# A change to a kernel

A Trainium2 kernel in raw Bass. Each change is traced through the code before it is run; then its result is given, and at the end why.

## The inputs

From the reference program:

~~~python
D_MODEL = 1024
BATCH = 1
SEQ = 1024
DEPTH = 1
DEC_BATCH = 8
DEC_SEQ = 1
PAST_LEN = 8192
PAGE_SIZE = 128
D_ATTN = D_MODEL // 2
D_CONV = D_MODEL // 2
N_HEADS = 8
HEAD_DIM = D_ATTN // N_HEADS
N_KV_HEADS = N_HEADS
N_IDX_HEADS = 8
IDX_DIM = 64
TOPK_MAX = 256
CONV_W = 31
N_BUCKETS = 32
MAX_DISTANCE = 128
Q_BLOCK = 128
EPS = 1e-6
D_IN_PROJ = 2 * D_ATTN + 2 * N_KV_HEADS * HEAD_DIM + N_IDX_HEADS * IDX_DIM + IDX_DIM + N_IDX_HEADS + 3 * D_CONV
kernel_name = "hymba_dsa_conformer_decode_step"
_drawn_inputs = setup_inputs
def setup_inputs(seed: int = 0) -> dict:
    key = jax.random.key(seed)
    ks = jax.random.split(key, 20)
    n_pages = PAST_LEN // PAGE_SIZE
    n_phys = (DEC_BATCH * n_pages * 5) // 4
    nrm = jax.random.normal
    f32 = jnp.float32
    x_prompt = nrm(ks[0], (BATCH, SEQ, D_MODEL), f32)
    x_sample = nrm(ks[1], (DEC_BATCH, DEC_SEQ, D_MODEL), f32)
    cache_k = nrm(ks[2], (DEPTH, n_phys, PAGE_SIZE, N_KV_HEADS, HEAD_DIM), f32)
    cache_v = nrm(ks[3], (DEPTH, n_phys, PAGE_SIZE, N_KV_HEADS, HEAD_DIM), f32)
    cache_k_idx = nrm(ks[4], (DEPTH, n_phys, PAGE_SIZE, IDX_DIM), f32)
    state_conv = 0.5 * nrm(ks[5], (DEPTH, DEC_BATCH, CONV_W - 1, D_CONV), f32)
    page_table = jax.random.permutation(ks[6], n_phys)[:DEC_BATCH * n_pages].reshape(DEC_BATCH, n_pages).astype(jnp.int32)
    rel_bias = 0.5 * nrm(ks[7], (N_BUCKETS, N_HEADS), f32)
    norm_g = 1.0 + 0.05 * nrm(ks[8], (DEPTH, D_MODEL), f32)
    w_in = nrm(ks[9], (DEPTH, D_MODEL, D_IN_PROJ), f32) * (D_MODEL ** -0.5)
    q_norm_g = 1.0 + 0.05 * nrm(ks[10], (DEPTH, HEAD_DIM), f32)
    k_norm_g = 1.0 + 0.05 * nrm(ks[11], (DEPTH, HEAD_DIM), f32)
    dw_w = nrm(ks[12], (DEPTH, CONV_W, D_CONV), f32) * (CONV_W ** -0.5)
    dw_b = 0.02 * nrm(ks[13], (DEPTH, D_CONV), f32)
    ln_g = 1.0 + 0.05 * nrm(ks[14], (DEPTH, D_CONV), f32)
    ln_b = 0.02 * nrm(ks[15], (DEPTH, D_CONV), f32)
    w_out = nrm(ks[16], (DEPTH, D_ATTN + D_CONV, D_MODEL), f32) * ((D_ATTN + D_CONV) ** -0.5)
    return {'x_prompt': x_prompt, 'x_sample': x_sample, 'cache_k': cache_k, 'cache_v': cache_v,
            'cache_k_idx': cache_k_idx, 'state_conv': state_conv, 'page_table': page_table,
            'rel_bias': rel_bias, 'norm_g': norm_g, 'w_in': w_in, 'q_norm_g': q_norm_g,
            'k_norm_g': k_norm_g, 'dw_w': dw_w, 'dw_b': dw_b, 'ln_g': ln_g, 'ln_b': ln_b,
            'w_out': w_out}
def setup_inputs(seed=0):
    import zlib
    import numpy as np
    out = dict(_drawn_inputs(seed))
    spreads = {}
    factors = {'rel_bias': 3.054, 'q_norm_g': 8.0, 'dw_b': 5.588, 'ln_g': 3.714, 'ln_b': 8.0}
    for name, (base, spread) in spreads.items():
        noise = np.random.default_rng([zlib.crc32(name.encode()), seed]).standard_normal(out[name].shape)
        drawn = base * np.exp(spread * noise) if base else spread * noise
        out[name] = jnp.asarray(drawn.astype(out[name].dtype))
    for name, factor in factors.items():
        out[name] = (out[name] * factor).astype(out[name].dtype)
    return out
~~~

## The kernel

This version passes the check below. Parts that the changes do not touch are left out, as marked.

~~~python
import concourse.bass as bass
from concourse import mybir
F32 = mybir.dt.float32
BF16 = mybir.dt.bfloat16
U16 = mybir.dt.uint16
U32 = mybir.dt.uint32
I32 = mybir.dt.int32
ALU = mybir.AluOpType
ACT = mybir.ActivationFunctionType
AXX = mybir.AxisListType.X
P = 128
D = 1024
KC = D // P
SEQ = 1024
NT = SEQ // P
NB = 8
ROWS = SEQ + NB
H = 8
HD = 64
DA = H * HD
TOPK = 256
PAST = 8192
PAGE = 128
# ... lines 24 to 26 left out
CW = 31
# ... lines 28 to 31 left out
BAND = 2 * P
FW = 3 * P
# ... lines 34 to 91 left out
class PsumPlan:
    def __init__(self, nc, units):
        self.units = units
        self.fs = {u: nc.alloc_semaphore(f"psum_full_{u}") for u in units}
        self.ds = {u: nc.alloc_semaphore(f"psum_drained_{u}") for u in units}
# ... lines 97 to 99 left out
        before = [(self.ds[u], self.n[u]) for u in self.units if self.n[u] and self.units[u] & self.units[unit]]
# ... lines 101 to 103 left out
    def full(self, tag):
        u, n = self.at[tag]
        return self.fs[u], n
    def drained(self, tag):
        u, n = self.at[tag]
        return self.ds[u], n
    def fill_sem(self, tag):
        return self.fs[self.at[tag][0]]
    def drain_sem(self, tag):
        return self.ds[self.at[tag][0]]
def build(nc, offs, x_prompt, x_sample, cache_k, cache_v, cache_ki, state_conv, page_table, rel_bias, norm_g,
# ... lines 115 to 117 left out
    scd = nc.dram_tensor("decode_scores", [NB * PAST], F32, kind="Internal").ap()
    tpd = nc.dram_tensor("bias_rows", [H, P * FW], F32, kind="Internal").ap()
# ... lines 120 to 129 left out
    def sb(name, shape, dt, off=None):
        return nc.alloc_sbuf_tensor_at(name, shape, dt, offset=region(nbytes(shape, dt)) if off is None else off)
# ... lines 132 to 134 left out
    rV = region(NT * 512 * 4)
# ... lines 136 to 138 left out
    rSC = region(4480 * 4)
    rKI = region(SEQ * 4)
    rTP = region(H * BAND * 4)
    rKV = region(8256)
# ... lines 143 to 153 left out
    qiT = sb("qiT", [P, 4, SEQ], F32, rQI)
# ... lines 155 to 157 left out
    kiN = sb("kiN", [P, NT, 2, HD], F32, rGC + 4096)
# ... lines 159 to 162 left out
    rows34 = sb("rows34", [CW + 3, 512], F32, rGC + 14080)
    kiS = sb("kiS", [NB, HD], F32, rGC + 16128)
# ... lines 165 to 167 left out
    mk = sb("mk", [P, 2, 512], F32, rGC + 8192)
    stN = sb("stN", [120, 2, 512], F32, rGC + 8192)
# ... lines 170 to 177 stand in the diff
    selnew = sb("selnew", [NB, P], F32, rSC + 1536)
    SC = sb("SC", [P, 4480], F32, rSC)
    kiT = sb("kiT", [P, SEQ], F32, rKI)
    TP = sb("TP", [P, H, BAND], F32, rTP)
    zN = sb("zN", [P, 2, 512], F32, rKV)
    nsq = sb("nsq", [P, 512], F32, rKV + 4096)
    ulast = sb("ulast", [CW - 1, 512], F32, rKV)
    unew = sb("unew", [NB, 512], F32, rKV + 4096)
    xs = sb("xs", [NB, D], F32, rKV)
    eqm = sb("eqm", [P, SEQ], BF16, rKV)
    junk = sb("junk", [P, SEQ], BF16, rKV + 4096)
# ... lines 189 to 207 left out
    def sk(name, shape, dt):
        o = kat[0]
        kat[0] += (nbytes(shape, dt) + 31) // 32 * 32
# ... lines 211 to 217 stand in the diff
    mcum = sb("mcum", [P, SEQ], U16, rQZ)
    rSD = region((SEG + 1) * 4)
# ... lines 220 to 226 left out
    ident = const("ident")
# ... lines 228 to 236 left out
    wI = sb("wI", [P, NT, 8], F32)
# ... lines 238 to 260 left out
    ix = sk("ix", [P, 8, 16], F32)
# ... lines 262 to 277 left out
    def sc(i):
        a = sum((j + 1) * P for j in range(2, i))
        return SC[:, a:a + (i + 1) * P]
    ps = nc.alloc_psum_tensor("ps", [P, 8, 512], F32)
# ... lines 282 to 284 left out
    plan = PsumPlan(nc, units)
    bank = {u: min(b) for u, b in units.items()}
    def pt(tag):
        return ps[:, bank[plan.at[tag][0]], :]
    def pair_of(tag, n):
        b = bank[plan.at[tag][0]]
        return ps[:, b:b + 2, :].rearrange("p b n -> p (b n)")[:, 0:n]
    sem = nc.alloc_semaphore
# ... lines 293 to 310 left out
    tp_out = sem("tp_out")
    tp_in = sem("tp_in")
# ... lines 313 to 316 left out
    ct_used = sem("ct_used")
    cleared = sem("cleared")
    qb_ready = sem("qb_ready")
    wb_ready = sem("wb_ready")
    snew_ready = sem("snew_ready")
# ... lines 322 to 328 stand in the diff
    cand_ready = sem("cand_ready")
    act_counted = sem("act_counted")
    pool_step = sem("pool_step")
# ... lines 332 to 335 left out
    u_done = sem("u_done")
# ... lines 337 to 358 left out
    ROW_GROUPS = ["qi", "v"]
    THIRD = ROWS // 3
    PIECES = 12
    QI_PIECES = [2, 5, 8, 11, 0, 1, 3, 4, 6, 7, 9, 10]
    def piece_rows(m):
        a = m % 3 * THIRD
# ... lines 365 to 371 stand in the diff
    DVE_BLOCKS = (5, 3)
    NA = len(ACT_BLOCKS)
    DVE_CHUNKS = [0, 1, 2, 3]
    NTAP = len(DVE_CHUNKS) * CW
# ... lines 376 to 379 left out
    V_AT = [42, 46, 50, 54]
    Y = [(t, half) for t in list(range(NT - 1, 0, -1)) + [NT, 0] for half in range(2)]
# ... lines 382 to 391 stand in the diff
    block.__enter__()
    @block.tensor
    def _(pe):
        seen = {}
        def wait(s, v):
            if seen.get(s.name, 0) < v:
                seen[s.name] = v
                pe.wait_ge(s, v)
        def begin(tag, unit):
            for s, v in plan.take(tag, unit):
                wait(s, v)
            return pt(tag)
        def mm(out, lhsT, rhs, start=True, stop=True):
            return nc.tensor.matmul(out, lhsT, rhs, start=start, stop=stop)
# ... lines 406 to 408 left out
        for t in range(NT):
            wait(x_normed, t + 1)
            for half in range(2):
# ... lines 412 to 414 left out
                last.then_inc(plan.fill_sem(("xt", t, half)), 1)
        wait(x_normed, NT + 1)
        o = begin(("xt", NT, 0), "b4")
        for k in range(KC):
            last = tr(o[:, k * NB:(k + 1) * NB], xs[:, k * P:(k + 1) * P], NB)
        last.then_inc(plan.fill_sem(("xt", NT, 0)), 1)
        wait(chan_in, 16 * 4)
        o = begin("chw", "b5")
        for c in range(4):
# ... lines 424 to 439 stand in the diff
            gi = ORDER.index(g)
            wait(w_in_sem[gi % 2], 16 * (gi // 2 + 1))
            c, a = m // 3, m % 3 * THIRD
            o = begin(("zt", g, m), f"b{ring[0] % 4}")
            ring[0] += 1
            for k in range(KC):
                last = mm(o[:, 0:THIRD], W[:, gi % 2, k, c * P:(c + 1) * P], xT[:, k, a:a + THIRD], k == 0, k == KC - 1)
            last.then_inc(plan.fill_sem(("zt", g, m)), 1)
        def back_to_rows(g):
            for m in range(2, PIECES, 3):
                wait(*plan.drained(("zt", g, m)))
# ... lines 451 to 454 left out
            last.then_inc(plan.fill_sem(("z", g, NT)), 1)
        def ki_transpose(t):
            wait(*plan.drained(("z", "kw", t)))
            o = begin(("kt", t), f"b{4 + t % 2}")
            tr(o[:, 0:P], kiN[:, t, :, :].rearrange("p a d -> p (a d)")).then_inc(plan.fill_sem(("kt", t)), 1)
# ... lines 460 to 466 left out
        mm(o[0:H, 0:FW], rb[0:NBK, 0:H], oneh[:, :]).then_inc(plan.fill_sem("tp"), 1)
        def last_rows(c):
            wait(u_done, 3 * c + 3)
            o = begin("cp", "b6") if c == 0 else pt("cp")
            last = tr(o[0:CW - 1, c * P:(c + 1) * P], uT[:, c, SEQ:SEQ + CW - 1])
            last.then_inc(plan.fill_sem("cp") if c == 3 else last_rows_read, 1)
# ... lines 473 to 478 left out
        def index_operands():
# ... lines 480 to 487 left out
            last.then_inc(plan.fill_sem("Qb"), 1)
            wait(wb_ready, 1)
            o = begin("Wb", "b5")
            mm(o[:, 0:16], wrep[:].rearrange("b a h -> b (a h)"), const("selpb", NB)).then_inc(plan.fill_sem("Wb"), 1)
        def own_score():
            wait(snew_ready, 1)
            o = begin("sn", "b6")
            mm(o[:, 0:1], selnew[:, :], sn[:, 8:9]).then_inc(plan.fill_sem("sn"), 1)
        for j, m in enumerate(QI_PIECES):
            transposed("qi", m)
            if j == 1:
                last_rows(3)
            if j == 4:
                back_to_rows("qi")
            if j == 5:
                wait(made["decode_u"], 1)
                o = begin("urow", "b7")
                for c in range(4):
                    last = tr(o[0:NB, c * P:(c + 1) * P], sT[:, 1, c, :])
# ... lines 507 to 514 stand in the diff
            o = begin(("dw", n), "b7")
# ... lines 516 to 522 stand in the diff
                src = ct[:, ch % 4].rearrange("p (j d c) -> p d j c", d=2, c=32)
# ... lines 524 to 551 stand in the diff
            transposed("gc", m)
        def equal_before():
            wait(made["equals_counted"], 1)
            o = begin("eqoff", "b6")
            mm(o[:, 0:1], const("strict"), dC[:, SEG:SEG + 1]).then_inc(plan.fill_sem("eqoff"), 1)
        def chosen_before():
            wait(made["chosen_counted"], 1)
            o = begin("off", "b7")
            mm(o[:, 0:1], const("strict"), dC[:, SEG:SEG + 1]).then_inc(plan.fill_sem("off"), 1)
        def rank_row(s):
# ... lines 562 to 565 left out
            mm(o[:, :], OH[r:r + 32, b % 2, tl * P:(tl + 1) * P], dM[r:r + 32, 0:SEG]).then_inc(plan.fill_sem(("gr", s)), 1)
        def rank_pages(q):
# ... lines 568 to 572 left out
            last.then_inc(plan.fill_sem(("pages", q)), 1)
        def norm_transpose(n):
# ... lines 575 to 581 left out
            last.then_inc(plan.fill_sem(("tr", g, t)), 1)
        def mean_of(tag, c_ap, n, unit, stat):
# ... lines 584 to 586 left out
            last.then_inc(plan.fill_sem((stat, tag)), 1)
        def sl(half):
            return slice(half * 512, (half + 1) * 512)
        def row_variances(half):
# ... lines 591 to 595 left out
            last.then_inc(plan.fill_sem(("vc", half)), 1)
        def spread_rows(half):
# ... lines 598 to 602 left out
            last.then_inc(plan.fill_sem(("rs", half)), 1)
        for n, (g, t) in enumerate(NORMED):
# ... lines 605 to 617 left out
            if n == 11:
                wait(taps_done, NTAP)
# ... lines 620 to 632 left out
        def scores(p):
# ... lines 634 to 638 left out
            L = (i + 1) * P
# ... lines 640 to 642 left out
            for a in range(0, L, 512):
                b = min(a + 512, L)
                for e in range(2):
                    r = slice(64 * e, 64 * e + 64)
                    last = mm(o[e][:, a:b], qT[r, h // 2, i * P:(i + 1) * P], kT[r, h // 2, a:b])
                    if b == L:
                        last.then_inc(plan.fill_sem(("S", 2 * p + e)), 1)
        def probs_transpose(n, grp):
# ... lines 651 to 655 left out
            last.then_inc(plan.fill_sem(("pt", n, grp)), 1)
# ... lines 657 to 748 left out
        def project(u, k, unit):
# ... lines 750 to 763 left out
            if k == KC - 1:
                last.then_inc(plan.fill_sem(("y", u)), 1)
# ... lines 766 to 787 left out
    def _(act):
        def copy(out, in_, tag, scale=1.0, func=ACT.Copy):
            act.wait_ge(*plan.full(tag))
            nc.scalar.activation(out, in_, func, scale=scale).then_inc(plan.drain_sem(tag), 1)
# ... lines 792 to 795 left out
        for t in range(NT + 1):
            act.wait_ge(x_in[t], 16)
            src = xn[:, t, :] if t < NT else xs[:, :]
# ... lines 799 to 801 left out
            nc.scalar.activation(sqj[0:n, :], src, ACT.Square, accum_out=ss[0:n, t:t + 1]).then_inc(x_sq, 1)
# ... lines 803 to 810 left out
        for t in range(NT + 1):
            tag = ("z", "kw", t)
            act.wait_ge(*plan.full(tag))
            if t < NT:
                nc.scalar.activation(kiN[:, t], pt(tag)[:, 0:HD].unsqueeze(1).broadcast_to([P, 2, HD]), ACT.Copy)
                nc.scalar.activation(wI[:, t, :], pt(tag)[:, HD:HD + 8], ACT.Copy, scale=8 ** -0.5).then_inc(plan.drain_sem(tag), 1)
            else:
                nc.scalar.activation(kiS[:, :], pt(tag)[0:NB, 0:HD], ACT.Copy)
                nc.scalar.activation(wS[:, :], pt(tag)[0:NB, HD:HD + 8], ACT.Copy, scale=8 ** -0.5).then_inc(plan.drain_sem(tag), 1)
# ... lines 820 to 823 left out
        def sample_row(g, func):
# ... lines 825 to 829 left out
            nc.scalar.activation(srow[:, :], pt(tag)[0:NB, :], func).then_inc(plan.drain_sem(tag), 1)
            act.wait_ge(*plan.drained(tag))
            nc.scalar.activation(ss[0:NB, 15:16], ss[0:NB, 14:15], ACT.Copy).then_inc(srow_done, 1)
# ... lines 833 to 839 left out
        for c in range(4):
# ... lines 841 to 843 left out
            for m in range(3 * c, 3 * c + 3):
                a, n = piece_rows(m)
                if m >= 2:
                    act.wait_ge(u_done, m - 1)
                piece_out("glua", m, glua_r[:, m % 2, 0:n], sT[:, 1], ACT.Copy)
        for j, m in enumerate(QI_PIECES):
            a, n = piece_rows(m)
            if j == 2:
                copy(ulast[:, :], pt("cp")[0:CW - 1, :], "cp")
            if j == 5:
                sample_row("qi", ACT.Copy)
            if j == 6:
                copy(unew[:, :], pt("urow")[0:NB, :], "urow")
            piece_out("qi", m, qiT[:, m // 3, a:a + n], sx, ACT.Copy)
        def scores_out(n):
            act.wait_ge(*plan.full(("dw", n)))
            if n >= 4:
                act.wait_ge(scd_out[n // 2 % 2], 64 * (n // 4))
            nc.scalar.activation(sc16[n // 2 % 2][:, :, n % 2, :], pt(("dw", n))[0:16, :].rearrange("p (j c) -> p c j", c=32),
# ... lines 863 to 868 stand in the diff
            act.wait_ge(drelu_done, n + 1)
            nc.scalar.activation(ss[0:NB, 15:16], ss[0:NB, 14:15], ACT.Copy).then_inc(plan.drain_sem(("ds", n)), 1)
            if n >= 1:
# ... lines 872 to 907 stand in the diff
                    copy(V[:, m, :], pt(("z", g, m)), ("z", g, m))
            if g == "ga":
                a, n = piece_rows(m)
                piece_out(g, m, gaT[:, m // 3, a:a + n], sT[:, 2], ACT.Silu)
# ... lines 912 to 918 stand in the diff
                s = sc(i)
                last = nc.scalar.activation(sgj[:, j, 0:s.shape[1]], s, ACT.Sign, bias=candn[:, j:j + 1].bitcast(F32),
                                            accum_out=acnt[:, j:j + 1])
            last.then_inc(act_counted, 1)
            while ev < evacuated_after(r):
                evacuate(*DURING_SEARCH[ev])
                ev += 1
        while ev < len(DURING_SEARCH):
            evacuate(*DURING_SEARCH[ev])
            ev += 1
        def norm_out(n):
            g, t = NORMED[n]
            if t < NT:
                dst = kT if g == "k" else qT
# ... lines 933 to 937 left out
                copy(dst[:, :, t * P:(t + 1) * P], pt(("tr", g, t)).rearrange("p (c n) -> p c n", c=4), ("tr", g, t),
                     scale=1.0 if g == "k" else -HD ** -0.5)
# ... lines 940 to 968 left out
        def exps(n):
            i, h = STEPS[n]
            L = (i + 1) * P
# ... lines 972 to 1007 left out
    def _(v):
        steps = [0]
        vec = nc.vector
# ... lines 1011 to 1036 left out
        for ch in range(8):
            last = vec.tensor_scalar(pidx[:, ch, :], pageF[:], 8.0, float(ch), ALU.mult, ALU.add)
# ... lines 1039 to 1041 left out
        link(vec.tensor_copy(PTf[:, 4:5], const("segbase")))
        v.wait_ge(*plan.drained(("z", "kw", NT)))
        vec.tensor_copy(wrep[:], wS[:, :].unsqueeze(1).broadcast_to([NB, 16, 8])).then_inc(wb_ready, 1)
# ... lines 1045 to 1052 stand in the diff
            for m in range(lo, hi):
                c, j = DVE_CHUNKS[m // CW], m % CW
                if m == 0:
                    v.wait_ge(uzero_done, 1)
                    v.wait_ge(*plan.drained("chw"))
                    v.wait_ge(ki_stored, 32)
                if j == 0:
                    v.wait_ge(u_done, 3 * c + 3)
                src = uT[:, c, j:j + SEQ]
                acc_ = ctmp[:, m // CW % 2, :]
                if j == 0:
                    ins = vec.tensor_scalar(acc_, src, chw[:, c, 0:1], chw[:, c, CW:CW + 1], ALU.mult, ALU.add)
                else:
                    v.wait_ge(taps_done, m)
                    if j == CW - 1:
                        if c < 3:
                            v.wait_ge(last_rows_read, c + 1)
                        else:
                            v.wait_ge(*plan.full("cp"))
                    ins = vec.scalar_tensor_tensor(conv[:, c, :] if j == CW - 1 else acc_, src, chw[:, c, j:j + 1], acc_, ALU.mult, ALU.add)
                ins.then_inc(taps_done, 1)
        taps(0, CW + 24)
# ... lines 1075 to 1081 stand in the diff
            src = pt("Qb")[r, 0:64].rearrange("p (d h a) -> p a d h", d=2, h=8)
            last = vec.tensor_copy(Qb[r, :, :, pb, :], src)
            if pb == 3:
                last.then_inc(plan.drain_sem("Qb"), 1)
# ... lines 1086 to 1090 left out
        vec.tensor_tensor(Wb[:].rearrange("p a b c -> p b a c"), pt("Wb")[:, 0:16].rearrange("p (b a) -> p b a", b=4).unsqueeze(3).broadcast_to([P, 4, 4, 4]),
                          const("maskw").rearrange("p (b c) -> p b c", b=4).unsqueeze(2).broadcast_to([P, 4, 4, 4]), ALU.mult).then_inc(plan.drain_sem("Wb"), 1)
# ... lines 1093 to 1095 left out
        link(vec.tensor_tensor(tmp, srow[:, :].rearrange("p (h d) -> p h d", h=H), kiS[:, :].unsqueeze(1).broadcast_to([NB, H, HD]), ALU.mult))
        link(vec.reduce_sum(sn[:, 0:8], tmp, AXX))
        link(vec.tensor_scalar(sn[:, 0:8], sn[:, 0:8], 0.0, HD ** -0.5, ALU.max, ALU.mult))
        link(vec.tensor_tensor(sn[:, 0:8], sn[:, 0:8], wS[:, :], ALU.mult))
# ... lines 1100 to 1119 stand in the diff
        link(vec.memset(c32[:].rearrange("p a b -> p (a b)"), 0.0))
        for i in range(2, NT):
            v.wait_ge(causal_done, i - 1)
        def count(op, against, first):
            for j in range(first, 7):
# ... lines 1125 to 1127 left out
                last = vec.tensor_scalar((eqm, junk)[j % 2][:, 0:s.shape[1]], s, against(j), 0.0, op, ALU.add,
# ... lines 1129 to 1173 left out
        def mask(j):
            s = rows[j]
            L = s.shape[1]
# ... lines 1177 to 1186 left out
        vec.tensor_tensor_scan(dC[:], dE[:], dE[:], 0.0, ALU.add, ALU.max).then_inc(made["equals_counted"], 1)
        def chosen():
            v.wait_ge(*plan.full("eqoff"))
            vec.tensor_tensor(dsc[:, 0:1], cnt[:, 6:7], pt("eqoff")[:, 0:1], ALU.subtract).then_inc(plan.drain_sem("eqoff"), 1)
# ... lines 1191 to 1193 left out
            vec.tensor_tensor_scan(dC[:], dM[:], dM[:], 0.0, ALU.add, ALU.max).then_inc(made["chosen_counted"], 1)
        pos = ix[:, 0, :]
        def ranks():
            v.wait_ge(*plan.full("off"))
            vec.tensor_copy(dsc[:, 1:2], pt("off")[:, 0:1]).then_inc(plan.drain_sem("off"), 1)
# ... lines 1199 to 1205 left out
        def positions(s):
# ... lines 1207 to 1210 left out
            vec.tensor_scalar(pv3[:].rearrange("p a b -> p (a b)"), pt(("gr", s)), const("rank")[:, tl:tl + 1], 0.0, ALU.is_le, ALU.add,
                              accum_out=pos[:, tl * 8 + b:tl * 8 + b + 1]).then_inc(plan.drain_sem(("gr", s)), 1)
        def pages(q):
            tag = ("pages", q)
            v.wait_ge(*plan.full(tag))
            vec.tensor_copy(ptr[:].rearrange("p (t b) c -> p b t c", t=2)[:, 2 * q:2 * q + 2],
                            pt(tag)[:, 0:20].rearrange("p (b t c) -> p b t c", b=2, t=2)).then_inc(plan.drain_sem(tag), 1)
# ... lines 1218 to 1246 left out
        def norm(n):
# ... lines 1248 to 1265 left out
            dst = zq[:, :].rearrange("p (h d) -> p h d", h=H) if (g, t) == ("q", NT) else o
# ... lines 1267 to 1316 left out
        def decode_piece(n):
# ... lines 1318 to 1360 left out
            if n == AT["logits"]:
                vec.scalar_tensor_tensor(LG[:].rearrange("p t b h -> p (t b h)"), LG[:].rearrange("p t b h -> p (t b h)"), HD ** -0.5,
                                         LB[:].rearrange("p t b h -> p (t b h)"), ALU.mult, ALU.add).then_inc(made["logits"], 1)
            if n == AT["own_flag"] + 1:
                v.wait_ge(*plan.full("isn"))
                vec.tensor_copy(s64[:, 0:1], pt("isn")[0:64, 0:1]).then_inc(plan.drain_sem("isn"), 1)
            if n == AT["own_logit"]:
                v.wait_ge(*plan.full("ln"))
                v.wait_ge(*plan.drained("isn"))
                vec.tensor_tensor(s64[:, 16:24], pt("ln")[0:64, 0:8], const("i64h", 64), ALU.mult).then_inc(plan.drain_sem("ln"), 1)
# ... lines 1371 to 1373 left out
            if n == AT["rows"]:
                v.wait_ge(*plan.full("lt"))
                vec.tensor_copy(LT[:, :], pt("lt")[0:64, 0:TOPK]).then_inc(plan.drain_sem("lt"), 1)
# ... lines 1377 to 1389 left out
            if n == AT["own_value"]:
                v.wait_ge(*plan.full("pn"))
                vec.tensor_copy(pn8[:, 8:16], pt("pn")[0:NB, 0:8]).then_inc(plan.drain_sem("pn"), 1)
                v.wait_ge(*plan.drained("pn"))
                vr = zsr[:, 2, :].rearrange("p (h d) -> p h d", h=H)
                vec.tensor_tensor(vr, vr, pn8[:, 8:16].unsqueeze(2).broadcast_to([NB, H, HD]), ALU.mult).then_inc(made["own_value"], 1)
            if n in (V_AT[1] + 1, V_AT[3] + 1):
# ... lines 1397 to 1399 left out
                vec.tensor_tensor(mk[:, half, :].rearrange("p (h d) -> p h d", h=H), pt(("pv", half)).rearrange("p (h d) -> p h d", h=H),
                                  const("head").unsqueeze(2).broadcast_to([P, H, HD]), ALU.mult).then_inc(plan.drain_sem(("pv", half)), 1)
                v.wait_ge(*plan.drained(("pv", half)))
                vec.memset(dsc[:, 4:5], 0.0).then_inc(made["row_masked"], 1)
            if n == AT["mix"] + 1:
                v.wait_ge(*plan.full("mixa"))
                vec.tensor_tensor(mixS[:, 0:4, :].rearrange("p c b -> p (c b)"), pt("mixa")[:, 0:32], sT[:, 2].rearrange("p c b -> p (c b)"),
                                  ALU.mult).then_inc(plan.drain_sem("mixa"), 1)
# ... lines 1408 to 1410 left out
        def attn_out(j):
# ... lines 1412 to 1414 left out
            vec.tensor_tensor(g, g, pt(("rr", i)).rearrange("p (c n) -> p c n", c=4), ALU.mult).then_inc(plan.drain_sem(("rr", i)), 1)
            v.wait_ge(*plan.full(("o", i)))
            v.wait_ge(*plan.drained(("rr", i)))
            vec.tensor_tensor(qT[:, :, i * P:(i + 1) * P], g, pt(("o", i)).rearrange("p (c n) -> p c n", c=4), ALU.mult).then_inc(plan.drain_sem(("o", i)), 1)
            v.wait_ge(*plan.drained(("o", i)))
            vec.memset(dsc[:, 3:4], 0.0).then_inc(at_ready, 1)
        def scale_rows(half):
            c_ap = half_of(conv, half)
            v.wait_ge(*plan.full(("rs", half)))
            vec.tensor_tensor(c_ap, c_ap, pt(("rs", half)).unsqueeze(1).broadcast_to([P, 4, 512]), ALU.mult) \
                .then_inc(plan.drain_sem(("rs", half)), 1)
            v.wait_ge(*plan.drained(("rs", half)))
            vec.memset(dsc[:, 6:7], 0.0).then_inc(lnn, 1)
        def residual(u):
# ... lines 1429 to 1432 left out
            vec.tensor_tensor(resid[u % 2][0:r, :], resid[u % 2][0:r, :], pt(("y", u))[0:r, :], ALU.add).then_inc(plan.drain_sem(("y", u)), 1)
        for m in range(PIECES - 4, PIECES):
            v.wait_ge(*plan.drained(("zt", "gc", m)))
        v.wait_ge(zn_out[0], zn_stored(16))
        v.wait_ge(zn_out[1], zn_stored(17))
        v.wait_ge(tp_in, 16)
        def minimum(n):
            i, h = STEPS[n]
            L = (i + 1) * P
# ... lines 1442 to 1453 left out
            vec.tensor_tensor_reduce(out=Pm[:, n % 3, 0:L], in0=s, in1=m, scale=1.0, scalar=3.0e38, op0=ALU.add, op1=ALU.min,
                                     accum_out=mn[:, n % 4:n % 4 + 1]).then_inc(plan.drain_sem(("S", n)), 1)
# ... lines 1456 to 1471 left out
        for u in range(sum(1 for a in Y_ADD if a < len(STEPS)), len(Y)):
            residual(u)
# ... lines 1474 to 1480 stand in the diff
        def load_cached(n):
            for ch in range(4 * n, 4 * n + 4):
# ... lines 1483 to 1486 left out
                else:
                    g.wait_ge(ct_ready, ch - 3)
                pool.indirect_dma_start(out=cin[:, ch % 4, :], out_offset=None, in_=pages_ap,
                                        in_offset=bass.IndirectOffsetOnAxis(ap=pidx[:, ch % 8, ch // 8:ch // 8 + 1], axis=0),
                                        bounds_check=NPHYS * 8 - 1, oob_is_err=False).then_inc(cin_in[ch % 4], 16)
# ... lines 1492 to 1497 left out
        for m in range(PIECES):
            a, n = piece_rows(m)
            g.wait_ge(*plan.drained(("zt", "glua", m)))
            g.wait_ge(*plan.drained(("zt", "glub", m)))
            d = uT[:, m // 3, CW - 1 + a:CW - 1 + a + n]
            pool.tensor_tensor(d, d, glua_r[:, m % 2, 0:n], ALU.mult).then_inc(u_done, 1)
        g.wait_ge(u_done, PIECES)
        for n in range(2, 8):
# ... lines 1506 to 1516 stand in the diff
        def fetch(src, col, dst, done):
            pool.indirect_dma_start(out=dst, out_offset=None, in_=src.rearrange("a n k h d -> (a n k) (h d)"),
                                    in_offset=bass.IndirectOffsetOnAxis(ap=idx[:, col:col + 1], axis=0),
                                    bounds_check=NPHYS * PAGE - 1, oob_is_err=False).then_inc(done, 16)
# ... lines 1521 to 1541 left out
    def _(sp):
        nstore = [0]
        def keep(dst, src):
            sp.dma_start(dst, src).then_inc(store, 16)
# ... lines 1546 to 1550 left out
        sp.dma_start(gqB[:, 0, :], kg[0:1, :].broadcast_to([P, HD])).then_inc(small_in, 16)
        sp.dma_start(gqB[:, 1, :], qg[0:1, :].broadcast_to([P, HD])).then_inc(small_in, 16)
        sp.dma_start(oneh[:, :], consts[0:NBK, offs["onehot"][0]:offs["onehot"][0] + FW]).then_inc(small_in, 16)
# ... lines 1554 to 1558 left out
        for j, src in enumerate((dw_w[0], dw_b, ln_g, ln_b)):
            dst = rows34[0:CW, :] if j == 0 else rows34[CW + j - 1:CW + j, :]
            sp.dma_start(dst, src).then_inc(chan_in, 16)
        def load_w(gi):
            g = ORDER[gi]
            a, n = COLS[g]
            if gi >= 2:
                before = ORDER[gi - 2]
                sp.wait_ge(*plan.full(("zt", before, QI_PIECES[-1] if before == "qi" else PIECES - 1) if before in TRANSPOSED else ("z", before, NT)))
# ... lines 1568 to 1574 left out
            sp.wait_ge(*plan.drained(("z", "kw", t)))
        sp.dma_start(ki_p[0, 0].rearrange("(t p) d -> p t d", p=P), kiN[:, :, 0, :]).then_inc(ki_stored, 16)
        sp.dma_start(ki_s[0, :, 0, :], kiS[:, :]).then_inc(ki_stored, 16)
# ... lines 1578 to 1585 stand in the diff
        sp.wait_ge(*plan.drained("urow"))
        sp.dma_start(conv_s[0, :, CW - 2, :], unew[:, :]).then_inc(un_out, 16)
        load_w(4)
        for n in range(1, 8, 2):
# ... lines 1590 to 1592 left out
            for pb in range(4):
                row = 2 * pair + pb // 2
                dst = bass.AP(scd.tensor, row * PAST + (pb % 2) * 32 * PAGE, [[16, 4], [64, 64], [1, 16]])
                sp.dma_start(dst, sc16[pair % 2][4 * pb:4 * pb + 4].rearrange("p c f j -> p (c f) j")).then_inc(scd_out[pair % 2], 16)
        sp.wait_ge(scd_out[0], 128)
# ... lines 1598 to 1603 stand in the diff
        sp.wait_ge(srow_done, 2)
        sp.dma_start(v_s[0, :, 0].rearrange("b h d -> b (h d)"), srow[:, :]).then_inc(srow_out, 16)
        load_w(6)
# ... lines 1607 to 1611 left out
        for n, (g, t) in enumerate(NORMED):
            if g == "k":
                sp.wait_ge(zn_ready, n + 1)
                src = zN[0:P if t < NT else NB, n % 2, :]
                if t < NT:
                    dst = k_p[0, 0, t * P:(t + 1) * P].rearrange("t h d -> t (h d)")
                else:
                    dst = k_s[0, :, 0].rearrange("b h d -> b (h d)")
                sp.dma_start(dst, src).then_inc(zn_out[n % 2], 16)
# ... lines 1621 to 1641 left out
        for u, (t, half) in enumerate(Y):
# ... lines 1643 to 1645 left out
            dst = y_p[0, t * P:(t + 1) * P, cs] if t < NT else y_s[:, 0, cs]
            sp.dma_start(dst, resid[u % 2][0:r, :]).then_inc(y_out[u % 2], 16)
# ... lines 1648 to 1676 left out
~~~

## The check

Each version is built for the chip and then run in the instruction-level simulator with its race detector on. The run must end, and the outputs must be finite and agree with the reference within bounds. A version can fail by a data race, a semaphore race, a deadlock, NaN or inf, wrong values, a read of memory that it has not written, or a refusal by the build. The simulator fills memory that was never written with NaN and refuses most reads of bytes that still belong to an earlier tile. The race detector takes semaphore waits and drains, with what follows from them, as order. Queue order serves between TensorE's matmuls and transposes, except in the row-tile case below; on another engine it does not order a compute instruction's write after an earlier compute instruction's read, whatever the distance. It also counts as data races, when nothing orders them, two engines on one PSUM bank and 32-partition quadrant, reads included; two matmuls from different row tiles of one tiling mode into one bank and quadrant; and two Pool instructions in which different Q7 cores both read or both write the same 16 partitions, the cores being counted from each operand's start partition. A wait on an engine's compute instruction covers its earlier compute instructions. Most reads of SBUF or PSUM bytes last written under another tensor's name are refused, padding included.

## Change 1, to the kernel above

~~~diff
--- before.py
+++ after.py
@@ -170,8 +170,8 @@
     stT = sb("stT", [P, 4, 240], F32, rGC + 12288)
     tprow = sb("tprow", [H, FW], F32, rV)
     sqj = sb("sqj", [P, D], F32, rV + 12288)
-    relu = sb("relu", [P, 2, 1024], F32, rV)
-    sc16 = [sb("sc16a", [16, 32, 2, 16], F32, rKV), sb("sc16b", [16, 32, 2, 16], F32, rV + 8192)]
+    relu = sb("relu", [P, 4, 512], F32, rTP)
+    sc16 = [sb("sc16a", [16, 32, 2, 16], F32, rKV), sb("sc16b", [16, 32, 2, 16], F32, rSC + 12800)]
     uT = sb("uT", [P, 4, CW - 1 + SEQ], F32, rU)
     conv = uT[:, :, CW - 1:CW - 1 + SEQ]
     oneh = sb("oneh", [NBK, FW], F32, rSC)
@@ -211,7 +211,6 @@
         assert kat[0] <= rKI + SEQ * 4
         return sb(name, shape, dt, o)
     rQZ = region(4 * P * 4)
-    qz = sb("qz", [P, 2, 2, P], F32, rQZ)
     resid = [sb("resid0", [P, 512], F32, rQZ), sb("resid1", [P, 512], F32, rKV + 6144)]
     vrow = sb("vrow", [P, 512], F32, rSC + 12800)
     vslot = [KVr[:, 0, :], KVr[:, 1, :], KVr[:, 2, :], vrow[:, :]]
@@ -322,7 +321,6 @@
     drelu_done = sem("drelu_done")
     scd_out = [sem(f"scd_out{i}") for i in range(2)]
     sd_in = sem("sd_in")
-    qz_ready = sem("qz_ready")
     relu_used = sem("relu_used")
     causal_done = sem("causal_done")
     masks_done = sem("masks_done")
@@ -365,7 +363,23 @@
         return a, min(THIRD, SEQ - a)
     RANKED = [(b, tl) for tl in range(2) for par in range(2) for b in range(par, NB, 2)]
     STEPS = [(i, h) for i in range(NT - 1, -1, -1) for h in range(H)]
-    INDEX_STEPS = [(i, h) for i in range(2, NT) for h in range(H)]
+    CHUNKS = [(i, hp, a) for i in range(2, NT) for hp in range(H // 2) for a in range(0, (i + 1) * P, 512)]
+    def width(n):
+        i, hp, a = CHUNKS[n]
+        return min(512, (i + 1) * P - a)
+    FIRST_SLOT, SLOTS = 2, NT + 1
+    def chunks_in(s):
+        last = sum(1 for x in CHUNKS if x[0] < NT - 1)
+        if s == SLOTS - 1:
+            return range(last, len(CHUNKS))
+        k, n = s - FIRST_SLOT, SLOTS - 1 - FIRST_SLOT
+        return range(max(k, 0) * last // n, max(k + 1, 0) * last // n)
+    def cached_in(s):
+        return [6, 7] if s == 7 else [s - 1] if 1 <= s < 7 else []
+    def halves(s):
+        c = chunks_in(s)
+        return c[:len(c) // 2], c[len(c) // 2:]
+    EVACUATED_EARLY = NT + 1
     DURING_SEARCH = [("v", m) for m in range(9)] + [("ga", m) for m in range(PIECES)] + [("gc", m) for m in range(PIECES)]
     BITS = 31
     ACT_BLOCKS = (7, 6, 4, 2)
@@ -382,10 +396,8 @@
     YEARLY = 8
     Y_FROM, Y_RATE = 34, 2
     Y_ADD = [Y_FROM + (8 * u + 7) // Y_RATE + 1 for u in range(YEARLY)]
-    def cached_before(n):
-        return min(8, (n + 1) // 5)
     def evacuated_after(r):
-        return min(len(DURING_SEARCH), (r + 1) * 33 // 32)
+        return min(len(DURING_SEARCH), EVACUATED_EARLY + r + 1)
     def zn_stored(n):
         return 16 * sum(1 for j in range(n % 2, n + 1, 2) if NORMED[j][0] == "k")
     block = nc.Block()
@@ -424,16 +436,18 @@
             last = tr(o[:, c * (CW + 3):(c + 1) * (CW + 3)], rows34[:, c * P:(c + 1) * P], CW + 3)
         last.then_inc(plan.fill_sem("chw"), 1)
         ring = [0]
-        def natural(g, t):
+        def natural(g, t, banks=4, between=None):
             gi = ORDER.index(g)
             n = COLS[g][1]
             wait(w_in_sem[gi % 2], 16 * (gi // 2 + 1))
             for half in range(2 if t < NT else 1):
                 wait(*plan.drained(("xt", t, half)))
             rows = P if t < NT else NB
-            o = begin(("z", g, t), f"b{ring[0] % 4}")
+            o = begin(("z", g, t), f"b{ring[0] % banks}")
             ring[0] += 1
             for k in range(KC):
+                if between and k == KC // 2:
+                    between()
                 last = mm(o[0:rows, 0:n], xT[:, k, t * P:t * P + rows], W[:, gi % 2, k, 0:n], k == 0, k == KC - 1)
             last.then_inc(plan.fill_sem(("z", g, t)), 1)
         def transposed(g, m):
@@ -507,8 +521,6 @@
                 last.then_inc(plan.fill_sem("urow"), 1)
             if j == 6:
                 index_operands()
-            if j == 9:
-                own_score()
         def weigh(n):
             wait(drelu_done, n + 1)
             wait(*plan.drained("Wb"))
@@ -516,7 +528,7 @@
             mm(o[0:16, :], Wb[:, n // 2].rearrange("p a b -> p (a b)"), drelu[:, n % 2, :]).then_inc(plan.fill_sem(("dw", n)), 1)
         def cached(n):
             wait(qb_ready, 1)
-            o = begin(("ds", n), f"b{4 + n % 2}")
+            o = begin(("ds", n), "b6")
             for g in range(4):
                 ch = n * 4 + g
                 wait(ct_ready, ch + 1)
@@ -524,28 +536,34 @@
                 for db in range(2):
                     last = mm(o[32 * g:32 * g + 32, :], Qb[:, n // 2, db].rearrange("p a h -> p (a h)"), src[:, db],
                               db == 0, db == 1)
-                last.then_inc(ct_used, 1)
-            nc.tensor.matmul(ps[0:1, 6, 0:1], ident[0:1, 0:1], ident[0:1, 0:1], start=True, stop=True) \
-                .then_inc(plan.fill_sem(("ds", n)), 1)
+                last.then_inc(ct_used if g < 3 else plan.fill_sem(("ds", n)), 1)
             if n >= 1:
                 weigh(n - 1)
             if n == 7:
                 weigh(7)
-        done = 0
-        for n, (i, h) in enumerate(INDEX_STEPS):
-            wait(qz_ready, n + 1)
-            begin(("ix", i, h), ("SA", "SB")[n % 2])
-            L = (i + 1) * P
-            o = pair_of(("ix", i, h), L)
-            for a in range(0, L, 512):
-                b = min(a + 512, L)
-                last = mm(o[:, a:b], qz[:, h % 2, n // 2 % 2, :], kiT[:, a:b])
-            last.then_inc(plan.fill_sem(("ix", i, h)), 1)
-            while done < cached_before(n):
-                cached(done)
-                done += 1
-        for t in range(NT + 1):
-            natural("v", t)
+        def index_scores(n):
+            i, hp, a = CHUNKS[n]
+            for m in range(PIECES):
+                wait(*plan.drained(("zt", "qi", m)))
+            for t in range(i + 1):
+                wait(*plan.drained(("kt", t)))
+            for e in range(2):
+                begin(("ix", n, e), f"b{2 + 2 * (n % 2) + e}")
+            for e in range(2):
+                r = slice(64 * e, 64 * e + 64)
+                mm(pt(("ix", n, e))[:, 0:width(n)], qiT[r, hp, i * P:(i + 1) * P], kiT[r, a:a + width(n)]).then_inc(plan.fill_sem(("ix", n, e)), 1)
+        for s in range(SLOTS):
+            one, two = halves(s)
+            def between():
+                for n in one:
+                    index_scores(n)
+            natural("v", s, 2, between)
+            for n in two:
+                index_scores(n)
+            if s == 1:
+                own_score()
+            for n in cached_in(s):
+                cached(n)
         for m in range(PIECES):
             transposed("ga", m)
         for m in range(PIECES):
@@ -863,6 +881,7 @@
                                  ACT.Copy).then_inc(plan.drain_sem(("dw", n)), 1)
         def cached_out(n):
             act.wait_ge(*plan.full(("ds", n)))
+            act.wait_ge(ct_used, 3 * (n + 1))
             if n >= 2:
                 act.wait_ge(*plan.full(("dw", n - 2)))
             nc.scalar.activation(drelu[:, n % 2, :], pt(("ds", n)), ACT.Relu, scale=HD ** -0.5).then_inc(drelu_done, 1)
@@ -872,36 +891,19 @@
                 scores_out(n - 1)
             if n == 7:
                 scores_out(7)
-        def index_query(n):
-            i, h = INDEX_STEPS[n]
-            r = 64 * (h % 2)
-            if n >= 4:
-                act.wait_ge(*plan.full(("ix",) + INDEX_STEPS[n - 4]))
-            nc.scalar.activation(qz[r:r + 64, h % 2, n // 2 % 2, :], qiT[r:r + 64, h // 2, i * P:(i + 1) * P], ACT.Copy).then_inc(qz_ready, 1)
-        done = 0
-        act.wait_ge(pool_step, 1)
-        for m in QI_PIECES[-4:]:
-            act.wait_ge(*plan.drained(("zt", "qi", m)))
-        for n in range(4):
-            index_query(n)
-        act.wait_ge(tp_out, 16)
-        for n, (i, h) in enumerate(INDEX_STEPS):
-            tag = ("ix", i, h)
-            L = (i + 1) * P
-            act.wait_ge(*plan.full(tag))
-            if n >= 2:
-                act.wait_ge(relu_used, n - 1)
-            nc.scalar.activation(relu[:, n % 2, 0:L], pair_of(tag, L), ACT.Relu, scale=HD ** -0.5).then_inc(plan.drain_sem(tag), 1)
-            if n + 4 < len(INDEX_STEPS):
-                index_query(n + 4)
-            while done < cached_before(n):
-                cached_out(done)
-                done += 1
+        def index_relu(n):
+            for e in range(2):
+                tag = ("ix", n, e)
+                u = 2 * n + e
+                act.wait_ge(*plan.full(tag))
+                if u >= 4:
+                    act.wait_ge(relu_used, u - 3)
+                nc.scalar.activation(relu[:, u % 4, 0:width(n)], pt(tag)[:, 0:width(n)], ACT.Relu, scale=HD ** -0.5).then_inc(plan.drain_sem(tag), 1)
         def evacuate(g, m):
             if g == "v":
                 if m == 0:
-                    act.wait_ge(relu_used, len(INDEX_STEPS))
-                    act.wait_ge(scd_out[1], 128)
+                    act.wait_ge(tp_out, 16)
+                    act.wait_ge(u_done, PIECES)
                 if m == NT:
                     sample_row(g, ACT.Copy)
                 else:
@@ -912,7 +914,13 @@
             if g == "gc":
                 a, n = piece_rows(m)
                 piece_out(g, m, gcT[:, m // 3, a:a + n], sT[:, 3], ACT.Silu)
-        ev = 0
+        for s in range(SLOTS):
+            for n in chunks_in(s):
+                index_relu(n)
+            for n in cached_in(s):
+                cached_out(n)
+            evacuate("v", s)
+        ev = EVACUATED_EARLY
         for r in range(BITS + 1):
             act.wait_ge(cand_ready, r + 1)
             for j, i in enumerate(ACT_BLOCKS):
@@ -1045,8 +1053,10 @@
         def cached_turn(n):
             for ch in range(4 * n, 4 * n + 4):
                 v.wait_ge(cin_in[ch % 4], 16 * (ch // 4 + 1))
-                if ch >= 4:
-                    v.wait_ge(ct_used, ch - 3)
+                if ch >= 4 and ch % 4 < 3:
+                    v.wait_ge(ct_used, 3 * (n - 1) + ch % 4 + 1)
+                elif ch >= 4:
+                    v.wait_ge(*plan.full(("ds", n - 1)))
                 vec.transpose(ct[:, ch % 4, :], cin[:, ch % 4, :]).then_inc(ct_ready, 1)
         cached_turn(0)
         def taps(lo, hi):
@@ -1075,7 +1085,7 @@
         for g in ("glub", "glua"):
             v.wait_ge(*plan.drained(("zt", g, PIECES - 1)))
         vec.tensor_tensor(sT[:, 1], sT[:, 1], sT[:, 0], ALU.mult).then_inc(made["decode_u"], 1)
-        taps(CW + 24, NTAP - 12)
+        taps(CW + 24, NTAP)
         v.wait_ge(*plan.full("Qb"))
         for pb in range(4):
             r = slice(32 * pb, 32 * pb + 32)
@@ -1100,20 +1110,24 @@
         vec.reduce_sum(sn[:, 8:9], sn[:, 0:8], AXX).then_inc(snew_ready, 1)
         v.wait_ge(*plan.full("sn"))
         vec.tensor_tensor(SD[:, SEG:SEG + 1], pt("sn")[:, 0:1], const("negcol"), ALU.add).then_inc(plan.drain_sem("sn"), 1)
-        taps(NTAP - 12, NTAP)
-        done = 0
-        for n, (i, h) in enumerate(INDEX_STEPS):
-            L = (i + 1) * P
-            v.wait_ge(*plan.drained(("ix", i, h)))
-            if h == 0:
-                vec.tensor_scalar(sc(i), relu[:, n % 2, 0:L], wI[:, i, h:h + 1], None, ALU.mult).then_inc(relu_used, 1)
-            else:
-                v.wait_ge(relu_used, n)
-                vec.scalar_tensor_tensor(sc(i), relu[:, n % 2, 0:L], wI[:, i, h:h + 1], sc(i), ALU.mult, ALU.add).then_inc(relu_used, 1)
-            while done < cached_before(n):
-                done += 1
-                if done < 8:
-                    cached_turn(done)
+        def weighted(n):
+            i, hp, a = CHUNKS[n]
+            if (i, hp, a) == (NT - 1, 0, 0):
+                v.wait_ge(scd_out[1], 128)
+            for e in range(2):
+                u, h = 2 * n + e, 2 * hp + e
+                src, dst = relu[:, u % 4, 0:width(n)], sc(i)[:, a:a + width(n)]
+                v.wait_ge(*plan.drained(("ix", n, e)))
+                if h == 0:
+                    vec.tensor_scalar(dst, src, wI[:, i, 0:1], None, ALU.mult).then_inc(relu_used, 1)
+                else:
+                    v.wait_ge(relu_used, u)
+                    vec.scalar_tensor_tensor(dst, src, wI[:, i, h:h + 1], dst, ALU.mult, ALU.add).then_inc(relu_used, 1)
+        for s in range(SLOTS):
+            for n in chunks_in(s):
+                weighted(n)
+            if 1 <= s < 8:
+                cached_turn(s)
         rows = [sc(i) for i in ACT_BLOCKS + DVE_BLOCKS] + [SD[:, :]]
         v.wait_ge(sd_in, 16)
         v.wait_ge(un_out, 16)
@@ -1474,7 +1488,6 @@
     @block.gpsimd
     def _(g):
         pool = nc.gpsimd
-        pool.memset(qz[:].rearrange("p a b n -> p (a b n)"), 0.0).then_inc(pool_step, 1)
         pool.memset(uT[:, :, 0:CW - 1], 0.0).then_inc(uzero_done, 1)
         g.wait_ge(pidx_ready, 1)
         pages_ap = cache_ki.rearrange("a n (c k) d -> (a n c) (k d)", c=8)
@@ -1506,11 +1519,11 @@
             load_cached(n)
         loaded(8)
         pool.memset(cmask, 0.0).then_inc(pool_step, 1)
-        g.wait_ge(pool_step, 2)
+        g.wait_ge(pool_step, 1)
         pool.affine_select(out=cmask[:, P:2 * P], in_=cmask[:, P:2 * P], compare_op=ALU.is_ge, fill=-MASKED, base=0,
                            pattern=[[-1, P]], channel_multiplier=1).then_inc(pool_step, 1)
         for i in range(2, NT):
-            g.wait_ge(relu_used, (i - 1) * H)
+            g.wait_ge(relu_used, 2 * sum(1 for x in CHUNKS if x[0] <= i))
             d = sc(i)[:, i * P:(i + 1) * P]
             pool.affine_select(out=d, in_=d, compare_op=ALU.is_ge, fill=NEG, base=0, pattern=[[-1, P]],
                                channel_multiplier=1).then_inc(causal_done, 1)
@@ -1578,8 +1591,6 @@
         load_w(2)
         sp.wait_ge(*plan.drained("tp"))
         sp.dma_start(tpd.rearrange("h (p x) -> h p x", p=P), tprow[:, :].unsqueeze(1).broadcast_to([H, P, FW])).then_inc(tp_out, 16)
-        sp.wait_ge(tp_out, 16)
-        sp.dma_start(TP[:], bass.AP(tpd.tensor, P - 1, [[FW - 1, P], [P * FW, H], [1, BAND]])).then_inc(tp_in, 16)
         load_w(3)
         sp.wait_ge(*plan.drained("cp"))
         sp.dma_start(conv_p[0, 0], ulast[:, :]).then_inc(ul_out, 16)
@@ -1598,6 +1609,9 @@
         sp.wait_ge(scd_out[1], 128)
         sp.dma_start(SD[:, 0:SEG], scd.rearrange("(p n) -> p n", n=SEG)).then_inc(sd_in, 16)
         load_w(5)
+        sp.wait_ge(relu_used, 2 * len(CHUNKS))
+        sp.wait_ge(tp_out, 16)
+        sp.dma_start(TP[:], bass.AP(tpd.tensor, P - 1, [[FW - 1, P], [P * FW, H], [1, BAND]])).then_inc(tp_in, 16)
         for t in range(NT):
             sp.wait_ge(*plan.drained(("z", "v", t)))
             keep(v_p[0, 0, t * P:(t + 1) * P].rearrange("t h d -> t (h d)"), V[:, t, :])
~~~

### Trace

1. Hunks in order.
- relu becomes [P,4,512] at rTP. sc16b moves from rV+8192 to rSC+12800.
- qz and qz_ready go.
- CHUNKS, width, chunks_in, cached_in, halves and EVACUATED_EARLY are new.
- evacuated_after changes.
- natural gains `banks` and `between`.
- own_score moves to slot 1.
- cached goes to b6, its trailing matmul goes, and ct_used counts 3 per turn.
- index_scores uses b2..b5, with two row tiles per chunk.
- ACT gets index_relu, and evacuate("v",0) has new waits.
- DVE: new ct waits, all taps before Qb, weighted replaces the loop.
- Pool: pool_step drops by one, and the causal waits are rescaled.
- SP: the TP load moves behind relu_used.

2. Schedule numbers. For i=2 and 3 there is one chunk per hp (widths 384, 512), and for i=4..7 two. That is 4+4+8·4=40 chunks, of which 32 have i<7. With n=6, slots 2..7 take 0-5, 5-10, 10-16, 16-21, 21-26, 26-32, and slot 8 takes 32-40. Slots 0 and 1 give range(0,0). Every chunk appears once, in order, on PE, ACT and DVE. relu_used ends at 80. Pool's waits are 8, 16, 32, 48, 64, 80, each the last increment of block i.

3. Do the score operands pair up correctly? kiN holds the key twice (`[P, NT, 2, HD]`), so the transpose puts it on partitions 0-63 and 64-127. `qiT[r, hp]` with r=64e is head 2hp+e. The product is the old zero-padded one with the zeros left out. Written data is waited for by `drained(("zt","qi",m))` and `drained(("kt",t))`.

4. Row tiles and PSUM banks. e=0 lands in b2 or b4, e=1 in b3 or b5, so the two row tiles never share a bank, as the Trainium skill's PSUM page demands. The accumulating v product sits in b0 or b1, and `between` interrupts it at k=4. A first_mm there clears only its own bank × quadrants, so the interrupted sum in b0/b1 survives. Each fill passes begin(), which takes the drains of overlapping units, and every ("ix",n,e) has one fill and one drain.

5. relu slots. For u=4 ACT waits relu_used ≥1, for u=79 ≥76: use u-4 has been read. DVE waits for the ("ix",n,e) drain before reading. For h>0 `v.wait_ge(relu_used, u)` orders the accumulation after every earlier write of sc(i), and h=0 writes fresh columns. Widths match between the write, `relu[:, u % 4, 0:width(n)]`, and the read.

6. Can relu and TP collide? Both are 8192 bytes at rTP. The TP load waits relu_used ≥80, after every read, and tp_out for its DRAM source. DVE still waits tp_in before attention, so TP is rewritten under its own name. ACT's first relu write is in slot 2, after evacuate("v",0) waited tp_out. Other tenants of rTP, if any, are in left-out lines.

7. sc16b at rSC+12800 is 32·2·16·4=4096 bytes, 12800 to 16896. sc(7) begins at column 384+512+640+768+896=3200, byte 12800, and ends at 16896: the same bytes. ACT fills sc16b during slots 3..7. DVE waits `scd_out[1]` ≥128 before chunk (7,0,0), which is two pairs of four 16-counts, hence all stores from it. sc(6) ends at 12800. oneh and selnew lie below 2048 bytes; DVE waited full("sn") first, and PE had read both by then. vrow comes later.

8. Is sc16a at rKV safe against the ulast store, with no wait in scores_out? Visible lines do not settle who waits ul_out. The old first cached turn followed own_score and snew_ready on PE. The new order keeps that: `if s == 1: own_score()` precedes `cached_in(1)` = [0]. Moving the last taps earlier only makes the DVE history before snew_ready longer.

9. cached without the trailing matmul. Four column tiles write four quadrants of b6. g=0,1,2 raise ct_used and g=3 raises the fill. ACT waits the fill and ct_used ≥3(n+1). Chunk ch=4n+g waits 3(n-1)+g+1, for instance ch=4 waits 1 and ch=6 waits 3; g=3 waits full(("ds",n-1)). Each matches the matching read of ct. sn in b6 is drained by DVE before ("ds",0) through begin.

10. Deadlock over the slots. Slot 1: PE own_score needs snew_ready; DVE reaches it after taps (cp was filled at j=1) and Qb/Wb (filled at j=6). Then cached(0) needs cached_turn(0), done early, while cached_turn(1) needs cached(0). Slot 7: cached(6) uses turn 6. Turn 7 then needs ct_used 19..21 and full ds 6, which cached(6) gives before cached(7) begins. ACT cached_out(6) drains ds 6, then scores_out(5) takes dw 5, filled in cached(6). cached_out(7) waits dw 5, drains, and takes dw 6 and dw 7. No cycle.
Slot 8: DVE waits scd_out[1]; the SP stores depend on dw and sit before SP's relu_used wait, so they can finish.

11. v weights in slot 0. Is v loaded before SP blocks on scd_out? ORDER is left out. load_w(6), placed after v's srow_done of 2, reuses the buffer of ORDER[4], which fits v=4; load_w(4) precedes the store loop. ga would then need load_w(5), which follows only scd_out. If v were index 5, slot 0 would wait for ever, but the printed order speaks against it.

12. Early evacuation of V. rV no longer holds relu or sc16b. tprow's reader is closed by tp_out, and Pool's readers by u_done ≥12. sqj is ACT's own early scratch, finished through x_sq before any z. srow for m=8 follows relu waits, hence follows DVE's read for sn. EVACUATED_EARLY=9 resumes at DURING_SEARCH[9], the first ga, after cand_ready. By then all index reads of qiT and all taps are done, so destinations overlaying those are free.

13. pool_step. The removed memset lowers the totals from 3 to 2. The printed wait becomes 1, which is the cmask memset. The removed ACT wait was the only other printed one. A left-out wait of 3 would hang, but none is shown. causal_done covers the earlier cmask work for anyone waiting on it.

14. Weighing. No printed line shows a fault. The riskiest new access is DVE's first write of sc(7) over sc16b, closed by `v.wait_ge(scd_out[1], 128)`. Next is relu against TP, closed by the SP wait on `2 * len(CHUNKS)`. What remains open is overlays in left-out lines (rSC's tail, rV, rTP) and a hidden pool_step wait. The forecast is a pass, with a data race as the likeliest miss.

Verdict before the run: it passes the check (chance of passing: 70 in 100).

### Result

The version passed the check. It also gave the right result on a Trainium2 chip.

## Why change 1 passed

A near version deadlocked:

~~~text
DeadlockException: Deadlock detected!
simulate(): machine quiescent with 6 timeline(s) still parked — deadlock:
  Core 0: DVE waits for SP, SP waits for ACT, ACT waits for DVE.
  Core 0: DVE is stuck at I-4996 (EventSemaphore, just before kernel.py:1117): scd_out1 (Sem164) is 64 and must be >= 128. SP I-7916 (DMACopy, kernel.py:1602) would add 16, but comes 1 instruction after I-7915, where SP is stuck; 3 more instructions would add to it.
[cut]
~~~

From that version to this one:

~~~diff
--- before.py
+++ after.py
@@ -370,6 +370,11 @@
     FIRST_SLOT, SLOTS = 2, NT + 1
     def chunks_in(s):
-        k, n = s - FIRST_SLOT, SLOTS - FIRST_SLOT
-        return range(max(k, 0) * len(CHUNKS) // n, max(k + 1, 0) * len(CHUNKS) // n)
+        last = sum(1 for x in CHUNKS if x[0] < NT - 1)
+        if s == SLOTS - 1:
+            return range(last, len(CHUNKS))
+        k, n = s - FIRST_SLOT, SLOTS - 1 - FIRST_SLOT
+        return range(max(k, 0) * last // n, max(k + 1, 0) * last // n)
+    def cached_in(s):
+        return [6, 7] if s == 7 else [s - 1] if 1 <= s < 7 else []
     def halves(s):
         c = chunks_in(s)
@@ -558,6 +563,6 @@
             if s == 1:
                 own_score()
-            if s >= 1:
-                cached(s - 1)
+            for n in cached_in(s):
+                cached(n)
         for m in range(PIECES):
             transposed("ga", m)
@@ -913,6 +918,6 @@
             for n in chunks_in(s):
                 index_relu(n)
-            if s >= 1:
-                cached_out(s - 1)
+            for n in cached_in(s):
+                cached_out(n)
             evacuate("v", s)
         ev = EVACUATED_EARLY
~~~

The easiest place to break is DVE's wait `v.wait_ge(scd_out[1], 128)` before chunk (7,0,0), put there because sc16b now shares bytes 12800 to 16896 of rSC with sc(7). The count 128 needs the stores of pair 3, which need `scores_out(6)` and `scores_out(7)`, both inside ACT's `cached_out(7)`, and DVE's own `cached_turn(7)`.

`if s == SLOTS - 1: return range(last, len(CHUNKS))` keeps chunks 32 to 39, all the i=7 chunks, in slot 8, and `[6, 7] if s == 7` puts PE's `cached(6)` and `cached(7)` and ACT's `cached_out(6)` and `cached_out(7)` in slot 7; DVE's `cached_turn(7)` was in slot 7 already. DVE therefore issues `cached_turn(7)`, and ACT the last scores, before slot 8.

The near version spread 40 chunks over seven slots: slot 7 took 28 to 33, so chunk 32 sat there ahead of `cached_turn(7)`, and `cached_out(7)` came in slot 8. Its message shows scd_out1 at 64, one pair stored. SP waits for ACT, most likely for a drain of dw, since the waits before the stores are in left-out lines. ACT is likely parked at chunk 34, use u=68, which wants relu_used 65 while DVE has given 64. DVE waits for SP.

The deciding rule comes from the code: a wait must not stand ahead, on any queue of the cycle, of work that its own count needs.

The trace in hindsight. Step 10 decided it: it found no cycle through slot 7 and noted that the stores precede SP's relu_used wait; step 7 had tied the overlay to the 128 wait. It did not spell out that `cached_turn(7)` precedes chunk 32 on DVE. Step 7 is false in "ACT fills sc16b during slots 3..7": `scores_out(2)` is first called in `cached_out(3)`, which runs in slot 4, so the fills fall in slots 4, 5 and 7. Step 11 rested on the left-out ORDER, steps 6, 8, 12 and 13 partly on unseen overlays or waits; the pass clears these doubts for the run.

To carry over. When a buffer is overlaid on a later destination and guarded by a store count, list the producers of that count on every queue and check that each is issued before the guarded work, slot by slot.
